# A change to a kernel

A Trainium2 kernel in raw Bass. Each change is traced through the code before it is run; then its result is given, and at the end why.

## The inputs

From the reference program:

~~~python
D_MODEL = 2048
BATCH = 1
SEQ = 256
DEPTH = 2
CHUNK = 64
N_META = 16
N_MIXERS = 2
N_MLA = (DEPTH + N_MIXERS - 1) // N_MIXERS
N_LRU = DEPTH // N_MIXERS
MLA_HEADS = 16
Q_LORA = 512
KV_LORA = 512
QK_NOPE = 128
QK_ROPE = 64
V_HEAD = 128
ROPE_THETA = 10000.0
Q_BLOCK = 128
D_RNN = D_MODEL
RNN_BLOCKS = 16
RNN_BW = D_RNN // RNN_BLOCKS
CONV_W = 4
LRU_C = 8.0
D_FF = -(-8 * D_MODEL // (3 * 256)) * 256
RMS_EPS = 1e-6
NEG_BIG = -1e30
HEAD_DIM = 64
HALF_DIM = HEAD_DIM // 2
N_MIXERS_2 = 4
N_HEADS_PER_MIXER = 8
MIX_WIDTH = N_MIXERS_2 * N_HEADS_PER_MIXER * HEAD_DIM
IN_COLS = 4 * MIX_WIDTH + N_HEADS_PER_MIXER
N_QK_NORMED = 3
DILATED_SEGMENTS = ((128, 1), (512, 4), (2048, 16))
MOBA_BLOCK = 256
MOBA_TOPK = 3
MOBA_Q_CHUNK = 64
NEG = -1e30
SCALE = HEAD_DIM ** -0.5
_drawn_inputs = setup_inputs
def setup_inputs(seed=0):
    out = dict(first_inputs(seed))
    for name, value in second_inputs(seed + 1).items():
        if name != "x":
            out[name + "_2"] = value
    return out
def setup_inputs(seed=0):
    import zlib
    import numpy as np
    out = dict(_drawn_inputs(seed))
    spreads = {}
    factors = {'norm_mix': 4.079,
     'mla_q_norm': 8.0,
     'mla_kv_norm': 8.0,
     'lru_b_gate_a': 8.0,
     'lru_b_gate_x': 8.0,
     'norm_gain_2': 4.891,
     'q_norm_gain_2': 8.0,
     'k_norm_gain_2': 8.0}
    for name, (base, spread) in spreads.items():
        noise = np.random.default_rng([zlib.crc32(name.encode()), seed]).standard_normal(out[name].shape)
        drawn = base * np.exp(spread * noise) if base else spread * noise
        out[name] = __import__('jax').numpy.asarray(drawn.astype(out[name].dtype))
    for name, factor in factors.items():
        out[name] = (out[name] * factor).astype(out[name].dtype)
    return out
~~~

## The kernel

This version passes the check below. Parts that the changes do not touch are left out, as marked.

~~~python
from contextlib import ExitStack
import concourse.bass as bass
import numpy as np
from concourse import mybir
F32 = mybir.dt.float32
F32R = mybir.dt.float32r
ALU = mybir.AluOpType
ACT = mybir.ActivationFunctionType
X = mybir.AxisListType.X
P = 128
D = 2048
KD = D // P
META = 16
SEQ = 256
T = META + SEQ
EPS = 1e-6
NEG = -1e30
CHUNK = 64
Q_LORA = 512
KV_LORA = 512
NC_LORA = Q_LORA // P
HEADS = 16
NOPE = 128
ROPE = 64
QK = NOPE + ROPE
VH = 128
MLA_SCALE = QK ** -0.5
# ... lines 28 to 33 left out
MIX = 2048
SCALE2 = HD ** -0.5
# ... lines 36 to 43 stand in the diff
             ("lam", KD), ("norm_2", 2 * KD), ("qg2", 6), ("kg2", 6), ("fb2", 16)]
    at, n = {}, 0
    for name, size in sizes:
        at[name] = n
        n += size
# ... lines 49 to 55 stand in the diff
        at[name] = (n, n + size)
        n += size
    return at, n
def constant_tables():
    at, n = table_columns()
    out = np.zeros((P, n), np.float32)
    p = np.arange(P)
    def put(name, value):
        out[:, at[name][0]:at[name][1]] = value
# ... lines 65 to 68 left out
    inv = np.float32(1.0) / (np.float32(10000.0) ** (np.arange(0, HD, 2, dtype=np.float32) / np.float32(HD)))
    ang = np.arange(T, dtype=np.float32)[:, None] * inv[None, :].astype(np.float32)
    row = p % HD % (HD // 2)
    sign = np.where(p % HD < HD // 2, -1.0, 1.0)
# ... lines 73 to 82 stand in the diff
        d = q - k
        count = ((d >= 0) & (d <= 128)) * 1 + ((d >= 0) & (d % 4 == 0)) + ((d >= 0) & (d % 16 == 0))
        return np.where(count > 0, np.log(np.maximum(count, 1)), NEG)
    put("dil_mask", two_tiles(dilated))
    put("causal", two_tiles(lambda q, k: np.where(k <= q, 0.0, NEG)))
    k = p[:, None]
    put("stick", np.concatenate([k < np.arange(2 * P)[None, :], k < p[None, :]], 1))
    put("after", p[:, None] > p[None, :])
# ... lines 91 to 97 stand in the diff
    with ExitStack() as ctx:
        sems = {}
        def sem(name):
            sems[name] = ctx.enter_context(nc.semaphore(name))
            return sems[name]
        def sb(name, shape, dt=F32, stack=ctx):
            return stack.enter_context(nc.sbuf_tensor(name, shape, dt))
        h = sb("h", [P, KD, T])
        x_hi = sb("x_hi", [P, KD, T], F32R)
        x_lo = sb("x_lo", [P, KD, T], F32R)
        raw = sb("raw", [P, RAW, SLOT])
        w_hi = sb("w_hi", [P, 2, SLOT], F32R)
        w_lo = sb("w_lo", [P, 2, SLOT], F32R)
        tab = sb("tab", [P, NT])
# ... lines 112 to 117 left out
        with ExitStack() as s:
# ... lines 119 to 121 left out
            kr_raw = sb("kr_raw", [P, T], F32, s)
            kr = sb("kr", [P, T], F32, s)
            rmix = sb("rmix", [P, T], F32, s)
            eps_r = sb("eps_r", [P, T], F32, s)
            mean_eps = sb("mean_eps", [P, T], F32, s)
            qn = sb("qn", [P, 2, T], F32, s)
# ... lines 128 to 140 stand in the diff
            sil = sb("sil", [P, 2, T], F32, s)
            gated = sb("gated", [P, 2, T], F32, s)
# ... lines 143 to 154 left out
        with ExitStack() as s:
# ... lines 156 to 176 left out
            cq = sb("cq", [P, 2, 8], F32, s)
        ps = ctx.enter_context(nc.psum_tensor("ps", [P, 8, 512], F32))
        def tb(name, rows=slice(0, P)):
            a, b = TC[name]
            return tab[rows, a:b]
# ... lines 182 to 188 left out
        lo_half = sem("lo_half")
        slot_half = sem("slot_half")
# ... lines 191 to 194 left out
        lo_made = sem("lo_made")
        slot_done = sem("slot_done")
        pair_free = [sem("pair0_free"), sem("pair1_free")]
# ... lines 198 to 207 left out
        xn_made = sem("xn_made")
        xhi_made = sem("xhi_made")
# ... lines 210 to 228 stand in the diff
        ms_exp = sem("ms_exp")
        ms_rec = sem("ms_rec")
        mp_made = sem("mp_made")
        mpt_made = sem("mpt_made")
        mpt_out = sem("mpt_out")
        mo_made = sem("mo_made")
        mo_hi = sem("mo_hi")
        mo_ready = sem("mo_ready")
# ... lines 237 to 305 left out
                self.n, self.p = n, (p0, p1)
        def after(place, turns, slots=4, blocks=1):
# ... lines 308 to 314 stand in the diff
        LRT = 2
        LWO = after(LRU, 4, 4 * LRT, LRT)
        FFN[1] = after(LWO, 4)
        B2 = after(FFN[1], 2 * (FT + 4))
# ... lines 319 to 349 left out
        def cols(w, k0, kn, col, n=256):
            v = w.rearrange("(k p) n -> p k n", p=P)[:, k0:k0 + kn, :]
            return v[:, :, col:col + n] if isinstance(col, int) else v[:, :, bass.ds(col, n)]
        def slot_view(t, i, kn, n):
            return t[:, i, 0:kn * n].rearrange("p (k n) -> p k n", k=kn)
        def chunk_at(t, c):
            return t[:, c, :] if isinstance(c, int) else t[:, bass.ds(c, 1), :].rearrange("p o t -> p (o t)")
        W8 = 8 * 256
# ... lines 358 to 364 stand in the diff
            def load(n, rn, src, kn, width, first=False):
                if not first:
                    sp.wait_ge(lo_made, n - RAW + 1 + 4 * rn)
                sp.dma_start(slot_view(raw, n % RAW, kn, width), src).then_inc(landed[n % RAW], 16)
# ... lines 369 to 372 left out
            def tokens_in(i):
                sp.dma_start(h[:, 4 * i:4 * i + 4, :], xv[:, 4 * i:4 * i + 4, :]).then_inc(x_in[i], 16)
            tokens_in(0)
            sp.dma_start(vec[:], vecs).then_inc(vecs_in, 16)
            sp.dma_start(slot_view(raw, 0, 8, 256)[:, 0:4, :], cols(mla_w_in, 0, 4, 0)).then_inc(first_in, 16)
            sp.dma_start(slot_view(raw, 0, 8, 256)[:, 4:8, :], cols(mla_w_in, 4, 4, 0)).then_inc(landed[0], 16)
            tokens_in(1)
            load(1, 0, cols(mla_w_in, 0, 8, 256), 8, 256, True)
            tokens_in(2)
            load(2, 0, cols(mla_w_in, 8, 8, 0), 8, 256, True)
            tokens_in(3)
# ... lines 384 to 394 stand in the diff
                        load(place.n + i, r, cols(w, 8 * (i // 2), 8, 512 * r + 256 * (i % 2)), 8, 256)
            def ffn(f):
# ... lines 397 to 456 left out
        def _(pe):
            def use_slot(n, rn, kn, width, k0, a_hi, a_lo, outs, first, last, moving_weights=False, at_chunk=None,
                         more=None):
                hi, lo = slot_view(w_hi, n % 2, kn, width), slot_view(w_lo, n % 2, kn, width)
                half = 4 if kn == 11 else kn // 2
                for k in range(kn):
                    if k == 0:
                        pe.wait_ge(lo_half, n + 1 + 4 * rn)
                    if k == half:
                        mm.then_inc(slot_half, 1)
                        pe.wait_ge(lo_made, n + 1 + 4 * rn)
                    if at_chunk is not None:
                        at_chunk(k0 + k)
                    for out, c in outs:
                        for i, (w, a) in enumerate(((hi, a_hi), (hi, a_lo), (lo, a_hi))):
                            if moving_weights:
                                l, r = a[:, k0 + k, c], w[:, k, :]
                            else:
                                l, r = w[:, k, c], a[:, k0 + k, :]
                            mm = pe.matmul(out, l, r, start=first and k == 0 and i == 0,
                                           stop=last and k == kn - 1 and i == 2)
                if more:
                    mm = more()
                mm.then_inc(slot_done, 1)
            def bank(b, n=T, rows=slice(0, P)):
                return ps[rows, b, 0:n]
            def pair_wait(x, count):
                if not isinstance(count, int) or count > 0:
                    pe.wait_ge(pair_free[x], count)
            def turn(place, rn, rp, kn, a_hi, a_lo, tokens, at_chunk=None, behind=None, values=False,
                     more=None):
                for i in range(4):
                    x, last = i % 2, i >= 2
                    if not last:
                        pair_wait(x, place.p[x] + rp)
# ... lines 492 to 497 left out
            def turns(place, count, kn, a_hi, a_lo, tokens, at_chunk=None, behind=None, add=0):
                turn(place, add, add, kn, a_hi, a_lo, tokens, at_chunk, behind)
                with pe.Fori(1, count) as r:
                    turn(place, r + add, r + add, kn, a_hi, a_lo, tokens)
            def sum_squares(nm, blocks, tokens, b=4, of=acc):
                pe.wait_ge(acc_made, nm.a0 + blocks + 1)
                for i in range(2):
                    mm = pe.matmul(bank(b, tokens), ones[:], of[:, i, 0:tokens], start=i == 0, stop=i == 1)
                mm.then_inc(ss_made, 1)
# ... lines 507 to 510 left out
            xh, xl = x_hi[:, :, :], x_lo[:, :, :]
            swap = tb("swap")
# ... lines 513 to 515 left out
            turn(Place(4, 1, 1), 0, 0, 8, xh, xl, T, behind={1: lambda: sum_squares(N_Q, 2, T, 4)})
            pe.wait_ge(pair_free[0], 2)
# ... lines 518 to 608 stand in the diff
                          normed(nm) if half == 0 else None,
                          {1: lambda: sum_squares(nm, 8, tokens)} if half == 0 else None)
# ... lines 611 to 614 left out
            def lru_turn(r, at_chunk=None):
                turn(LRU, LRT * r, LRT * r, 8, xh, xl, T, at_chunk,
                     {1: lambda: sum_squares(N_MIX1, 8, T)} if at_chunk else None)
                def gates(x):
# ... lines 619 to 621 left out
                    for c in range(2):
                        pe.wait_ge(xc_ready, 2 * x + c + 1 + 4 * r)
                        for g in range(2):
                            at = slice(W8 + P * (2 * c + g), W8 + P * (2 * c + g + 1))
                            hi, lo = w_hi[:, n % 2, at], w_lo[:, n % 2, at]
                            for i, (w, a) in enumerate(((hi, xc_hi), (hi, xc_lo), (lo, xc_hi))):
                                mm = pe.matmul(bank(4 + 2 * c + g), w, a[:, 2 * x + c, :], start=i == 0, stop=i == 2)
# ... lines 629 to 780 left out
        def _(act):
            def hi(n, rn, width, wider=False):
                act.wait_ge(landed[n % RAW], 16 * (n // RAW + 1) + 16 * rn)
                a = first_part(width)
                if n >= 2:
                    act.wait_ge(slot_done if wider else slot_half, n - 1 + 4 * rn)
                act.activation(w_hi[:, n % 2, 0:a], raw[:, n % RAW, 0:a], ACT.Copy).then_inc(hi_half, 1)
                if n >= 2:
                    act.wait_ge(slot_done, n - 1 + 4 * rn)
                act.activation(w_hi[:, n % 2, a:width], raw[:, n % RAW, a:width], ACT.Copy).then_inc(hi_made, 1)
# ... lines 791 to 826 left out
            def turns(place, count, width, read_out=lambda r: nothing, tail=None, add=0, begin=0):
                with act.Fori(begin, count - 1) as r:
                    turn(place, r + add, width, read_out(r), width)
                turn(place, count - 1 + add, width, read_out(count - 1), tail)
# ... lines 831 to 862 left out
            for t, nm in enumerate((N_Q, N_KV)):
                def latents(x):
                    act.wait_ge(slot_done, 4 * t + x + 3)
# ... lines 866 to 870 left out
                    act.sem_inc(pair_free[x], 1)
                if t == 0:
# ... lines 873 to 878 left out
                    act.activation(rmix[:], ps[:, 6, 0:T], ACT.Ln, bias=EPS, scale=1.0 / D).then_inc(ln_made, 1)
                    act.wait_ge(ln_made, N_MIX0.n0 + 1)
                    act.activation(rmix[:], rmix[:], ACT.Exp, scale=-0.5).then_inc(rmix_made, 1)
# ... lines 882 to 887 left out
            def latent_rsqrt(nm):
                act.wait_ge(eps_added, nm.n0)
                act.activation(rstd[:], mean_eps[:], ACT.Ln).then_inc(ln_made, 1)
                act.wait_ge(ln_made, nm.n0 + 1)
# ... lines 892 to 941 stand in the diff
                    turn(place, r, width, squares(r), width)
                hi(place.n + 2, 3, width)
                hi(place.n + 3, 3, width)
# ... lines 945 to 961 left out
            def ffn(f, nm, tokens, next_norm, next_gain):
                for half in range(2):
                    place = up_place(f, half)
                    base = FT * (2 * f + half)
                    def read_out(r):
                        def one(x):
                            if x == 0:
                                act.wait_ge(pair_free[0], place.p[0] + r + 1)
# ... lines 970 to 1180 left out
        def _(dve):
            def lo(n, rn, width):
                a = first_part(width)
                dve.wait_ge(hi_half, n + 1 + 4 * rn)
                dve.tensor_tensor(w_lo[:, n % 2, 0:a], raw[:, n % RAW, 0:a],
                                  w_hi[:, n % 2, 0:a].bitcast(F32), ALU.subtract).then_inc(lo_half, 1)
                dve.wait_ge(hi_made, n + 1 + 4 * rn)
                dve.tensor_tensor(w_lo[:, n % 2, a:width], raw[:, n % RAW, a:width],
                                  w_hi[:, n % 2, a:width].bitcast(F32), ALU.subtract).then_inc(lo_made, 1)
# ... lines 1190 to 1231 left out
            def turns(place, count, width, read_out, tail=None, begin=0):
                with dve.Fori(begin, count - 1) as r:
                    turn(place, r, width, read_out(r), width)
                turn(place, count - 1, width, read_out(count - 1), tail)
            def add_residual(place, tokens, nm=None, add=0, sym=0):
                def of(r):
                    def one(x):
                        dve.wait_ge(slot_done, place.n + x + 3 + 4 * (r + add))
                        hv = h[:, bass.ds(4 * r + 2 * x, 2), T - tokens:T]
                        dve.tensor_tensor(hv, ps[:, 2 * x:2 * x + 2, 0:tokens], hv, ALU.add).then_inc(pair_free[x], 1)
# ... lines 1242 to 1249 left out
            def into_norm(place, width, nm, gain, tokens, begin=0):
                ro = add_residual(place, tokens, nm)
                def scaled_lower(chunks):
                    for c in chunks:
                        dve.wait_ge(xhi_made, nm.hi0 + c + 1)
                        dve.scalar_tensor_tensor(x_lo[:, c, 0:tokens], h[:, c, T - tokens:T], gain(c),
                                                 x_hi[:, c, 0:tokens].bitcast(F32), ALU.mult, ALU.subtract).then_inc(x_ready, 1)
# ... lines 1257 to 1268 left out
                accumulate(nm, 7, tokens)
                scaled_lower(range(12, 16))
# ... lines 1271 to 1280 stand in the diff
            dve.tensor_tensor(vc("norm_2", 0, KD), vc("norm_2", 0, KD), vc("norm_final", 0, KD), ALU.mult).then_inc(gains_made, 1)
            dve.wait_ge(gains_made, 1)
            def mix_lower(chunks):
                for c in chunks:
                    dve.wait_ge(xhi_made, c + 1)
                    dve.scalar_tensor_tensor(x_lo[:, c, :], h[:, c, :], vc("norm_mix", c), x_hi[:, c, :].bitcast(F32),
                                             ALU.mult, ALU.subtract).then_inc(x_ready, 1)
            mix_lower(range(4))
            dve.wait_ge(hi_half, 1)
            dve.tensor_tensor(w_lo[:, 0, 0:W8 // 2], raw[:, 0, 0:W8 // 2], w_hi[:, 0, 0:W8 // 2].bitcast(F32),
                              ALU.subtract).then_inc(lo_half, 1)
            dve.wait_ge(hi_made, 1)
            dve.tensor_tensor(w_lo[:, 0, W8 // 2:W8], raw[:, 0, W8 // 2:W8], w_hi[:, 0, W8 // 2:W8].bitcast(F32),
                              ALU.subtract).then_inc(lo_made, 1)
# ... lines 1295 to 1318 left out
            lo(8, 0, KD * P)
            for x in range(2):
# ... lines 1321 to 1388 stand in the diff
            lo(WO.n + 5, 0, W8)
            wo(0)(1)
# ... lines 1391 to 1393 left out
            def ffn(f, nm, tokens, next_norm, next_gain):
                for half in range(2):
                    place = up_place(f, half)
                    base = FT * (2 * f + half)
                    def read_out(r):
                        def one(x):
                            if x == 0:
                                dve.wait_ge(slot_done, place.n + 3 + 4 * r)
                                dve.wait_ge(rstd_made, nm.n0)
                                dve.tensor_tensor(sil[:, :, 0:tokens], ps[:, 0:2, 0:tokens], rms(tokens),
                                                  ALU.mult).then_inc(pair_free[0], 1)
                                return
                            dve.wait_ge(slot_done, place.n + 4 + 4 * r)
                            dve.tensor_tensor(gated[:, :, 0:tokens], ps[:, 2:4, 0:tokens], rms(tokens),
                                              ALU.mult).then_inc(pair_free[1], 1)
                            dve.wait_ge(pair_free[1], place.p[1] + 1 + r)
                            dve.wait_ge(sil_made, base + 1 + r)
                            dve.tensor_tensor(gated[:, :, 0:tokens], gated[:, :, 0:tokens], sil[:, :, 0:tokens],
                                              ALU.mult).then_inc(gated_made, 1)
                            dve.wait_ge(hidhi_made, base + 1 + r)
                            at = bass.ds(2 * r, 2)
                            dve.tensor_tensor(hid_lo[:, at, 0:tokens], gated[:, :, 0:tokens],
                                              hid_hi[:, at, 0:tokens].bitcast(F32), ALU.subtract).then_inc(hid_ready, 1)
# ... lines 1417 to 1754 left out
def kernel(**inputs):
# ... lines 1756 to 1762 left out
    vecs = np.concatenate([
# ... lines 1764 to 1767 left out
        np.broadcast_to(a["forget_bias_2"].reshape(1, 16), (P, 16))], axis=1)
    assert vecs.shape[1] == vector_columns()[1]
    w_in_2 = a["w_in_2"]
# ... lines 1771 to 1780 stand in the diff
        "w_in_2": w_in_2, "w_out_2": a["w_out_2"],
    }
    arrays = {k: np.ascontiguousarray(v) for k, v in arrays.items()}
# ... lines 1784 to 1786 left out
    build(nc, outT=outT, **aps)
    r = run_bass_kernel_spmd(nc, [{k + "_dram": v for k, v in arrays.items()}], core_ids=[0])
    return np.ascontiguousarray(r.results[0]["outT_dram"].T).reshape(1, SEQ, D)
~~~

## The check

Each version is built for the chip and then run in the instruction-level simulator with its race detector on. The run must end, and the outputs must be finite and agree with the reference within bounds. A version can fail by a data race, a semaphore race, a deadlock, NaN or inf, wrong values, a read of memory that it has not written, or a refusal by the build. The simulator fills memory that was never written with NaN and refuses most reads of bytes that still belong to an earlier tile.

## Change 1, to the kernel above

~~~diff
--- before.py
+++ after.py
@@ -36,8 +36,10 @@
 RAW = 4
 SLOT = 11 * 256
 PASS_SLOTS = 4
-QT = ((0, 0, 128), (80, 0, 256), (144, 64, 272))
-AB = 384
+PAIRS = HEADS // 2
+UQ = 2 * QK
+QT = ((0, 0, 80), (80, 128, 208), (144, 384, 272))
+MS = 656
 def vector_columns():
     sizes = [("norm_mix", 2 * KD), ("norm_ffn", 2 * KD), ("norm_final", KD), ("q_norm", NC_LORA),
              ("kv_norm", NC_LORA), ("conv_w", CONV * KD), ("conv_b", KD), ("b_ga", KD), ("b_gx", KD),
@@ -49,7 +51,7 @@
     return at, n
 def table_columns():
     sizes = [("ident", P), ("ones", P), ("pairs", P), ("swap", P), ("cos", T), ("sin", T),
-             ("mla_mask", AB + T), ("dil_mask", 384), ("causal", 384), ("stick", 384),
+             ("mla_mask", MS), ("dil_mask", 384), ("causal", 384), ("stick", 384),
              ("after", P), ("upto8", P), ("ones8", P)]
     at, n = {}, 0
     for name, size in sizes:
@@ -73,10 +75,10 @@
     put("cos", np.cos(ang).T[row])
     put("sin", np.sin(ang).T[row] * sign[:, None])
     chunk = np.where(np.arange(T) < META, 0, 1 + (np.arange(T) - META) // CHUNK)
-    masks = []
-    for q0, _, keys in QT:
-        masks.append(np.where(chunk[None, :keys] <= chunk[np.minimum(q0 + p, T - 1)][:, None], 0.0, NEG))
-    put("mla_mask", np.concatenate(masks, 1))
+    masks = np.zeros((P, MS), np.float32)
+    for q0, at_key, keys in QT:
+        masks[:, at_key:at_key + keys] = np.where(chunk[None, :keys] <= chunk[np.minimum(q0 + p, T - 1)][:, None], 0.0, NEG)
+    put("mla_mask", masks)
     def two_tiles(f):
         return np.concatenate([f(p[:, None], p[None, :]), f(P + p[:, None], np.arange(2 * P)[None, :])], 1)
     def dilated(q, k):
@@ -91,7 +93,7 @@
     put("upto8", 8.0 * (p[:, None] <= p[None, :]))
     put("ones8", 8.0)
     return out
-def build(nc, xT, vecs, tables, wf, mla_w_in, mla_w_uq, mla_w_ukv, mla_w_o, lru_w_in, lru_y_gates,
+def build(nc, xT, vecs, tables, wf, mla_w_in, mla_w_kr, mla_w_uq, mla_w_ukv, mla_w_o, lru_w_in, lru_y_gates,
           lru_w_o, ffn_w_gu, ffn_w_down, w_in_2, w_out_2, outT):
     VC, NV = vector_columns()
     TC, NT = table_columns()
@@ -128,13 +130,13 @@
             qr_raw = sb("qr_raw", [P, T], F32, s)
             qr = sb("qr", [P, T], F32, s)
             kn = sb("kn", [P, 2, T], F32, s)
-            vT = sb("vT", [P, T], F32, s)
-            vv = sb("vv", [P, 2, 3, VH], F32, s)
+            vT = sb("vT", [P, 2, T], F32, s)
+            vv = sb("vv", [P, 4, 3, VH], F32, s)
             r1 = sb("r1", [P, T], F32, s)
             r2 = sb("r2", [P, T], F32, s)
-            ms = sb("ms", [P, AB + T], F32, s)
-            mpt = sb("mpt", [P, 528], F32, s)
-            mstat = sb("mstat", [P, 3, 4], F32, s)
+            ms = sb("ms", [P, 2, MS], F32, s)
+            mpt = sb("mpt", [P, 2, 528], F32, s)
+            mstat = sb("mstat", [P, 3, 2, 3], F32, s)
         with ExitStack() as s:
             hid_hi = sb("hid_hi", [P, KH, T], F32R, s)
             hid_lo = sb("hid_lo", [P, KH, T], F32R, s)
@@ -210,19 +212,23 @@
         x_ready = sem("x_ready")
         sp_hi = sem("sp_hi")
         sp_ready = sem("sp_ready")
-        rope_padded = sem("rope_padded")
+        pads_made = sem("pads_made")
         kr_rot = sem("kr_rot")
         kr_part = sem("kr_part")
         kr_made = sem("kr_made")
-        qn_made = sem("qn_made")
+        q_done = sem("q_done")
+        qn_out = sem("qn_out")
         qr_out = sem("qr_out")
         q_rot = sem("q_rot")
         r1_made = sem("r1_made")
         qr_made = sem("qr_made")
-        kn_done = sem("kn_done")
+        r2_made = sem("r2_made")
+        k_done = sem("k_done")
+        v_done = sem("v_done")
         kn_out = sem("kn_out")
         vt_out = sem("vt_out")
         v_turned = sem("v_turned")
+        vv_out = sem("vv_out")
         ms_made = sem("ms_made")
         ms_masked = sem("ms_masked")
         ms_max = sem("ms_max")
@@ -308,7 +314,7 @@
             return Place(place.n + turns * slots, place.p[0] + turns * blocks, place.p[1] + turns * blocks)
         IN = Place(0, 0, 0)
         HEAD = Place(9, 3, 2)
-        WO = after(HEAD, HEADS, 2, 1)
+        WO = after(HEAD, PAIRS, 2, 0)
         FT = FH // 256
         FFN = [after(WO, 4), None]
         LRU = after(FFN[0], 2 * (FT + 4))
@@ -358,7 +364,7 @@
         W11 = 11 * 256
         WG = W8 + 4 * P
         def first_part(width):
-            return {W8: 4 * 256, W11: 4 * 256, WG: 4 * 256, 4 * QK: 2 * QK, 4 * 256: 2 * 256}[width]
+            return {W8: 4 * 256, W11: 4 * 256, WG: 4 * 256, 4 * UQ: 2 * UQ}[width]
         block = ctx.enter_context(nc.Block())
         @block.sync
         def _(sp):
@@ -384,11 +390,11 @@
             load(3, 0, cols(mla_w_in, 8, 8, 256), 8, 256, True)
             sp.dma_start(tab[:], tables).then_inc(tables_in, 16)
             latents(1)
-            load(8, 0, cols(mla_w_in, 0, KD, Q_LORA + KV_LORA - ROPE, P), KD, P)
-            with sp.Fori(0, HEADS // 2) as r:
+            load(8, 0, cols(mla_w_kr, 0, KD, 0, P), KD, P)
+            with sp.Fori(0, PAIRS // 2) as r:
                 for i in range(2):
-                    load(HEAD.n + 2 * i, r, cols(mla_w_uq, 0, 4, (2 * r + i) * QK, QK), 4, QK)
-                    load(HEAD.n + 2 * i + 1, r, cols(mla_w_ukv, 0, 4, (2 * r + i) * 256, 256), 4, 256)
+                    load(HEAD.n + 2 * i, r, cols(mla_w_uq, 0, 4, (2 * r + i) * UQ, UQ), 4, UQ)
+                    load(HEAD.n + 2 * i + 1, r, cols(mla_w_ukv, 0, 4, (2 * r + i) * 512, 512), 4, 512)
             def square(place, w, begin=0):
                 with sp.Fori(begin, 4) as r:
                     for i in range(4):
@@ -518,91 +524,136 @@
             use_slot(8, 0, KD, P, 0, xh, xl, [(bank(0), slice(0, P))], True, True)
             sum_squares(N_KV, 2, T, 5)
             pe.wait_ge(tables_in, 16)
-            pe.wait_ge(rope_padded, 6)
+            pe.wait_ge(pads_made, 4)
             pe.wait_ge(pair_free[0], 3)
             pe.matmul(bank(6), swap, kr_raw[:], start=True, stop=True).then_inc(kr_rot, 1)
             cq = (c_hi[:, 0:NC_LORA, :], c_lo[:, 0:NC_LORA, :])
             ck = (c_hi[:, NC_LORA:, :], c_lo[:, NC_LORA:, :])
-            def project(hs, r):
-                pair_wait(0, HEAD.p[0] + hs + 2 * r)
-                use_slot(HEAD.n + 2 * hs, r, 4, QK, 0, *cq,
-                         [(bank(0), slice(0, P)), (bank(1), slice(ROPE, QK))], True, True)
-                if hs == 0:
+            def three_passes(out, w, a, at, rows, first, last):
+                for k in rows:
+                    for i, (wt, x) in enumerate(((w[0], a[0]), (w[0], a[1]), (w[1], a[0]))):
+                        mm = pe.matmul(out, wt[:, k, at:at + P], x[:, k, :], start=first and k == rows[0] and i == 0,
+                                       stop=last and k == rows[-1] and i == 2)
+                return mm
+            def project(hs, r, begins=False):
+                n = HEAD.n + 2 * hs
+                w = slot_view(w_hi, n % 2, 4, UQ), slot_view(w_lo, n % 2, 4, UQ)
+                if begins:
+                    pe.wait_ge(pair_free[1], HEAD.p[1])
+                else:
+                    pe.wait_ge(vv_out, hs + 2 * r)
+                pe.wait_ge(lo_half, n + 1 + 4 * r)
+                three_passes(bank(2), w, cq, 0, (0, 1), True, False)
+                pe.wait_ge(lo_made, n + 1 + 4 * r)
+                three_passes(bank(2), w, cq, 0, (2, 3), False, True).then_inc(q_done, 1)
+                three_passes(bank(3), w, cq, P, (0, 1, 2, 3), True, True).then_inc(q_done, 1)
+                if begins:
+                    pe.wait_ge(pair_free[0], HEAD.p[0])
+                else:
+                    pe.wait_ge(mo_ready, 2 * hs - 1 + 4 * r)
+                three_passes(bank(0), w, cq, 2 * P, (0, 1), True, False).then_inc(slot_half, 1)
+                three_passes(bank(0), w, cq, 2 * P, (2, 3), False, True).then_inc(slot_done, 1)
+                n = n + 1
+                w = slot_view(w_hi, n % 2, 4, 512), slot_view(w_lo, n % 2, 4, 512)
+                if begins:
                     pe.wait_ge(x_ready, N_KV.hi0 + NC_LORA)
-                pair_wait(1, HEAD.p[1] + hs + 2 * r)
-                n = HEAD.n + 2 * hs + 1
-                hi, lo = slot_view(w_hi, n % 2, 4, 256), slot_view(w_lo, n % 2, 4, 256)
-                passes = ((hi, ck[0]), (hi, ck[1]), (lo, ck[0]))
-                for k in range(4):
-                    if k % 2 == 0:
-                        pe.wait_ge((lo_half, lo_made)[k // 2], n + 1 + 4 * r)
-                    for i, (w, a) in enumerate(passes):
-                        mm = pe.matmul(bank(2), w[:, k, 0:P], a[:, k, :], start=k == 0 and i == 0, stop=k == 3 and i == 2)
-                mm.then_inc(kn_done, 1)
+                pe.wait_ge(lo_half, n + 1 + 4 * r)
+                three_passes(bank(1), w, ck, 0, (0, 1), True, False)
+                pe.wait_ge(lo_made, n + 1 + 4 * r)
+                three_passes(bank(1), w, ck, 0, (2, 3), False, True).then_inc(k_done, 1)
                 pe.wait_ge(qr_out, hs + 1 + 2 * r)
-                pe.matmul(bank(1), swap, qr_raw[:], start=True, stop=True).then_inc(q_rot, 1)
-                for k in range(4):
-                    if k == 2:
-                        mm.then_inc(slot_half, 1)
-                    for i, (w, a) in enumerate(passes):
-                        mm = pe.matmul(bank(3), w[:, k, P:2 * P], a[:, k, :], start=k == 0 and i == 0, stop=k == 3 and i == 2)
-                mm.then_inc(slot_done, 1)
+                pe.matmul(bank(0), swap, qr_raw[:], start=True, stop=True).then_inc(q_rot, 1)
+                if not begins:
+                    pe.wait_ge(ms_masked, hs + 2 * r)
+                three_passes(bank(4), w, ck, 2 * P, (0, 1, 2, 3), True, True).then_inc(k_done, 1)
+                pe.wait_ge(qn_out, 2 * hs + 2 + 4 * r)
+                three_passes(bank(2), w, ck, P, (0, 1, 2, 3), True, True).then_inc(v_done, 1)
+                three_passes(bank(3), w, ck, 3 * P, (0, 1), True, False).then_inc(slot_half, 1)
+                three_passes(bank(3), w, ck, 3 * P, (2, 3), False, True).then_inc(slot_done, 1)
             def turn_values(hs, r):
-                pe.wait_ge(vt_out, hs + 1 + 2 * r)
-                for tt in range(3):
-                    tn = min(P, T - P * tt)
-                    mm = pe.transpose(ps[0:tn, 3, VH * tt:VH * tt + VH], vT[:, P * tt:P * tt + tn], tb("ident"))
-                mm.then_inc(v_turned, 1)
-            def scores(hs, r):
-                u = hs % 2
-                if hs == 0:
+                for x in range(2):
+                    pe.wait_ge(vt_out, 2 * hs + x + 1 + 4 * r)
+                    for tt in range(3):
+                        tn = min(P, T - P * tt)
+                        mm = pe.transpose(ps[0:tn, 2 + x, VH * tt:VH * tt + VH], vT[:, x, P * tt:P * tt + tn], tb("ident"))
+                    mm.then_inc(v_turned, 1)
+            def scores(hs, r, begins=False):
+                if begins:
                     pe.wait_ge(kr_made, 1)
-                pe.wait_ge(qr_made, hs + 1 + 2 * r)
-                pe.wait_ge(kn_out, hs + 1 + 2 * r)
-                for i, (q0, _, keys) in enumerate(QT):
-                    out = (ps[:, 4, 0:128], ps[:, 4, 128:384], ps[:, 5, 0:T])[i]
-                    pe.matmul(out, qn[:, u, q0:q0 + P], kn[:, u, 0:keys], start=True, stop=False)
-                    mm = pe.matmul(out, qr[:, q0:q0 + P], kr[:, 0:keys], start=False, stop=True)
+                    pe.wait_ge(qr_made, 1)
+                pe.wait_ge(kn_out, 2 * hs + 2 + 4 * r)
+                def out(x, i):
+                    return (ps[:, 4 + 2 * x, 0:80], ps[:, 4 + 2 * x, 128:336], ps[:, 5 + 2 * x, 0:T])[i]
+                def nope(x, i, start):
+                    q0, _, keys = QT[i]
+                    return pe.matmul(out(x, i), qn[:, x, q0:q0 + P], kn[:, x, 0:keys], start=start, stop=not start)
+                def rope(x, i, start):
+                    q0, _, keys = QT[i]
+                    rows = slice(ROPE * x, ROPE * x + ROPE)
+                    return pe.matmul(out(x, i), qr[rows, q0:q0 + P], kr[rows, 0:keys], start=start, stop=not start)
+                for x in range(2):
+                    nope(x, 0, True)
+                    nope(x, 2, True)
+                for i in (0, 2, 1):
+                    for x in range(2):
+                        rope(x, i, i == 1)
+                for x in range(2):
+                    mm = nope(x, 1, False)
                 mm.then_inc(ms_made, 1)
-            def turn_probs(hs, r):
-                pe.wait_ge(mo_ready, hs + 1 + 2 * r)
+            def turn_probs(hs, r, banks):
                 pe.wait_ge(mp_made, hs + 1 + 2 * r)
                 idn = TC["ident"][0]
-                for i, (q0, _, keys) in enumerate(QT):
-                    n_q = min(P, QT[1][0]) if i == 0 else P
-                    base = (0, 128, 384)[i]
-                    for kt in range(-(-keys // P)):
-                        n = min(P, keys - P * kt)
-                        out = (ps[0:n, 6, q0:q0 + n_q], ps[0:n, 6, T + q0 - 80:T + q0 - 80 + n_q], ps[0:n, 7, 384:512])[kt]
-                        mm = pe.transpose(out, ms[0:n_q, base + P * kt:base + P * kt + n], tab[0:n_q, idn:idn + n_q])
-                mm.then_inc(mpt_made, 1)
-            def values(hs, r):
-                u = hs % 2
-                pe.wait_ge(mpt_out, hs + 1 + 2 * r)
-                pe.wait_ge(pair_free[1], HEAD.p[1] + hs + 1 + 2 * r)
-                pe.matmul(ps[:, 7, 0:T], vv[:, u, 0, :], mpt[:, 0:T], start=True, stop=False)
-                pe.matmul(ps[:, 7, 80:T], vv[:, u, 1, :], mpt[:, T:T + 192], start=False, stop=False)
-                pe.matmul(ps[:, 7, 208:T], vv[:, u, 2, :], mpt[:, 464:528], start=False,
-                          stop=True).then_inc(mo_made, 1)
-            def head_step(hs, r):
+                for x in range(2):
+                    for i, (q0, at_key, keys) in enumerate(QT):
+                        n_q = QT[1][0] if i == 0 else P
+                        for kt in range(-(-keys // P)):
+                            n = 16 if kt == 2 else P
+                            out = (ps[0:n, banks[x], q0:q0 + n_q], ps[0:n, banks[x], T + q0 - 80:T + q0 - 80 + n_q],
+                                   ps[0:n, 5 + 2 * x, 384:512])[kt]
+                            mm = pe.transpose(out, ms[0:n_q, x, at_key + P * kt:at_key + P * kt + n],
+                                              tab[0:n_q, idn:idn + n_q])
+                    mm.then_inc(mpt_made, 1)
+            def values(hs, r, banks):
+                for x in range(2):
+                    u = 2 * (hs % 2) + x
+                    pe.wait_ge(mpt_out, 2 * hs + x + 1 + 4 * r)
+                    out = ps[:, banks[x], 0:T]
+                    pe.matmul(out, vv[:, u, 0, :], mpt[:, x, 0:T], start=True, stop=False)
+                    pe.matmul(out[:, 80:T], vv[:, u, 1, :], mpt[:, x, T:T + 192], start=False, stop=False)
+                    pe.matmul(out[:, 208:T], vv[:, u, 2, :], mpt[:, x, 464:528], start=False,
+                              stop=True).then_inc(mo_made, 1)
+            def pair_step(hs, r, ends=False):
                 project(hs, r)
-                turn_probs(hs - 1, r)
+                pe.wait_ge(qr_made, hs + 1 + 2 * r)
+                pe.wait_ge(kn_out, 2 * hs + 1 + 4 * r)
+                turn_probs(hs - 1, r, (0, 1))
                 scores(hs, r)
+                if ends:
+                    values(hs - 1, r, (0, 1))
                 turn_values(hs, r)
-                values(hs - 1, r)
+                if not ends:
+                    values(hs - 1, r, (0, 1))
             pe.wait_ge(x_ready, N_Q.hi0 + NC_LORA)
-            project(0, 0)
-            scores(0, 0)
+            project(0, 0, True)
+            scores(0, 0, True)
             turn_values(0, 0)
-            with pe.Fori(0, HEADS // 2 - 1) as r:
-                head_step(1, r)
-                head_step(2, r)
-            head_step(HEADS - 1, 0)
-            def all_heads(k):
+            with pe.Fori(0, PAIRS // 2 - 1) as r:
+                pair_step(1, r)
+                pair_step(2, r)
+            pair_step(PAIRS - 1, 0, True)
+            def last_pair(k):
+                if k == KD - 5:
+                    values(PAIRS - 1, 0, (5, 7))
+                if k == KD - 2:
+                    pe.wait_ge(mo_ready, HEADS)
                 if k == KD - 1:
                     pe.wait_ge(mo_ready, HEADS + 1)
-            turns(WO, 4, 8, xh, xl, T, all_heads,
-                  {0: lambda: turn_probs(HEADS - 1, 0), 1: lambda: values(HEADS - 1, 0)})
+            def turn_last():
+                pe.wait_ge(ms_masked, PAIRS)
+                turn_probs(PAIRS - 1, 0, (4, 6))
+            pe.wait_ge(mo_ready, HEADS - 1)
+            pe.wait_ge(vv_out, PAIRS)
+            turns(WO, 4, 8, xh, xl, T, last_pair, {1: turn_last})
             def ffn(f, nm, tokens):
                 for half in range(2):
                     turns(up_place(f, half), FT, 8, x_hi[:, :, 0:tokens], x_lo[:, :, 0:tokens], tokens,
@@ -892,50 +943,67 @@
                 act.activation(rstd[:], rstd[:], ACT.Exp, scale=-0.5).then_inc(rstd_made, 1)
             latent_rsqrt(N_Q)
             upper(N_Q, NC_LORA, c_hi[:, 0:NC_LORA, :], T)
-            hi(HEAD.n, 0, 4 * QK)
+            hi(HEAD.n, 0, 4 * UQ)
             latent_rsqrt(N_KV)
             upper(N_KV, NC_LORA, c_hi[:, NC_LORA:, :], T)
-            hi(HEAD.n + 1, 0, 4 * 256)
-            def probs_out(hs, r):
-                act.wait_ge(mpt_made, hs + 1 + 2 * r)
-                act.activation(mpt[:, 0:464], ps[:, 6, 0:464], ACT.Copy)
-                act.activation(mpt[0:16, 464:528], ps[0:16, 7, 448:512], ACT.Copy).then_inc(mpt_out, 1)
+            hi(HEAD.n + 1, 0, W8)
+            def probs_out(hs, r, banks=(0, 1)):
+                for x in range(2):
+                    act.wait_ge(mpt_made, 2 * hs + x + 1 + 4 * r)
+                    act.activation(mpt[:, x, 0:464], ps[:, banks[x], 0:464], ACT.Copy)
+                    act.activation(mpt[0:16, x, 464:528], ps[0:16, 5 + 2 * x, 448:512], ACT.Copy).then_inc(mpt_out, 1)
             def exps(hs, r):
                 act.wait_ge(ms_max, hs + 1 + 2 * r)
-                for i, (a, b) in enumerate(((0, 128), (128, 384), (384, 656))):
-                    e = act.activation(ms[:, a:b], ms[:, a:b], ACT.Exp, bias=mstat[:, 0, i:i + 1], accum_out=mstat[:, 1, i:i + 1])
+                for x in range(2):
+                    for i, (_, at_key, keys) in enumerate(QT):
+                        two = ms[:, x, at_key:at_key + keys]
+                        e = act.activation(two, two, ACT.Exp, bias=mstat[:, 0, x, i:i + 1], accum_out=mstat[:, 1, x, i:i + 1])
                 e.then_inc(ms_exp, 1)
-            def head_result(hs, r):
-                act.wait_ge(mo_made, hs + 1 + 2 * r)
-                dst = chunk_at(x_hi, hs if isinstance(r, int) else 2 * r + hs)
-                act.activation(dst, ps[:, 7, 0:T], ACT.Copy).then_inc(mo_hi, 1)
-            def head_step(hs, r, widths=(4 * QK, 4 * 256)):
-                u = hs % 2
+            def pair_result(hs, r, banks=(0, 1)):
+                for x in range(2):
+                    act.wait_ge(mo_made, 2 * hs + x + 1 + 4 * r)
+                    act.activation(chunk_at(x_hi, 2 * hs + x + 4 * r), ps[:, banks[x], 0:T], ACT.Copy).then_inc(mo_hi, 1)
+            def values_out(hs, r):
+                for x in range(2):
+                    u = 2 * (hs % 2) + x
+                    act.wait_ge(v_turned, 2 * hs + x + 1 + 4 * r)
+                    act.activation(vv[:, u, 0:2, :], ps[:, 2 + x, 0:2 * VH].rearrange("p (a v) -> p a v", a=2), ACT.Copy)
+                    v = act.activation(vv[0:16, u, 2, :], ps[0:16, 2 + x, 2 * VH:3 * VH], ACT.Copy)
+                v.then_inc(vv_out, 1)
+            def pair_step(hs, r, widths=(4 * UQ, W8)):
+                for x in range(2):
+                    act.wait_ge(q_done, 2 * hs + x + 1 + 4 * r)
+                    act.activation(qn[:, x, :], ps[:, 2 + x, 0:T], ACT.Copy).then_inc(qn_out, 1)
                 hi(HEAD.n + 2 * hs + 2, r, widths[0], widths[0] == W8)
-                act.wait_ge(slot_done, HEAD.n + 2 * hs + 1 + 4 * r)
-                act.activation(qn[:, u, :], ps[:, 0, 0:T], ACT.Copy).then_inc(qn_made, 1)
-                act.wait_ge(kn_done, hs + 1 + 2 * r)
-                act.activation(kn[:, u, :], ps[:, 2, 0:T], ACT.Copy).then_inc(kn_out, 1)
-                hi(HEAD.n + 2 * hs + 3, r, widths[1], widths[1] == W8)
-                act.wait_ge(slot_done, HEAD.n + 2 * hs + 2 + 4 * r)
-                act.activation(vT[:], ps[:, 3, 0:T], ACT.Copy).then_inc(vt_out, 1)
+                for x in range(2):
+                    act.wait_ge(k_done, 2 * hs + x + 1 + 4 * r)
+                    act.activation(kn[:, x, :], ps[:, (1, 4)[x], 0:T], ACT.Copy).then_inc(kn_out, 1)
+                for x in range(2):
+                    if x == 0:
+                        act.wait_ge(v_done, hs + 1 + 2 * r)
+                    else:
+                        act.wait_ge(slot_done, HEAD.n + 2 * hs + 2 + 4 * r)
+                    act.activation(vT[:, x, :], ps[:, 2 + x, 0:T], ACT.Copy).then_inc(vt_out, 1)
                 if hs > 0:
                     probs_out(hs - 1, r)
-                act.wait_ge(v_turned, hs + 1 + 2 * r)
-                act.activation(vv[:, u, 0:2, :], ps[:, 3, 0:2 * VH].rearrange("p (a v) -> p a v", a=2), ACT.Copy)
-                act.activation(vv[0:16, u, 2, :], ps[0:16, 3, 2 * VH:3 * VH], ACT.Copy).then_inc(pair_free[1], 1)
+                hi(HEAD.n + 2 * hs + 3, r, widths[1])
+                if widths[0] == W8:
+                    pair_result(hs - 1, r)
+                    values_out(hs, r)
+                else:
+                    values_out(hs, r)
+                    if hs > 0:
+                        pair_result(hs - 1, r)
                 exps(hs, r)
-                if hs > 0:
-                    head_result(hs - 1, r)
-            head_step(0, 0)
-            with act.Fori(0, HEADS // 2 - 1) as r:
-                head_step(1, r)
-                head_step(2, r)
-            head_step(HEADS - 1, 0, (W8, W8))
+            pair_step(0, 0)
+            with act.Fori(0, PAIRS // 2 - 1) as r:
+                pair_step(1, r)
+                pair_step(2, r)
+            pair_step(PAIRS - 1, 0, (W8, W8))
             hi(WO.n + 2, 0, W8)
-            probs_out(HEADS - 1, 0)
             hi(WO.n + 3, 0, W8)
-            head_result(HEADS - 1, 0)
+            probs_out(PAIRS - 1, 0, (4, 6))
+            pair_result(PAIRS - 1, 0, (5, 7))
             def into_norm(place, width, nm, gain, tokens, begin=0):
                 squares = squares_of(place, nm, tokens)
                 with act.Fori(begin, 3) as r:
@@ -1271,10 +1339,10 @@
             def rms(tokens):
                 return rstd[:, 0:tokens].unsqueeze(1).broadcast_to([P, 2, tokens])
             dve.memset(ones[:], 1.0).then_inc(ones_made, 1)
-            for t in (kr_raw, kr, qr_raw, qr):
-                dve.memset(t[0:64, :], 0.0).then_inc(rope_padded, 1)
-            dve.memset(vv[:, :, 2, :], 0.0).then_inc(rope_padded, 1)
-            dve.memset(mpt[:, 464:528], 0.0).then_inc(rope_padded, 1)
+            dve.memset(vv[:, :, 2, :], 0.0).then_inc(pads_made, 1)
+            dve.memset(mpt[:, :, 464:528], 0.0).then_inc(pads_made, 1)
+            dve.memset(ms[:, :, 80:128], 0.0).then_inc(pads_made, 1)
+            dve.memset(ms[:, :, 336:384], 0.0).then_inc(pads_made, 1)
             clear(N_MIX0)
             dve.sem_inc(mo_ready, 1)
             dve.wait_ge(vecs_in, 16)
@@ -1321,68 +1389,71 @@
                 accumulate(N_KV, x, T)
             norm(N_Q, cr[:, 0:NC_LORA, :], NC_LORA, lambda c: vc("q_norm", c),
                  c_hi[:, 0:NC_LORA, :], c_lo[:, 0:NC_LORA, :], T)
-            lo(HEAD.n, 0, 4 * QK)
+            lo(HEAD.n, 0, 4 * UQ)
             dve.wait_ge(slot_done, 9)
             dve.wait_ge(rmix_made, 1)
-            dve.tensor_tensor(kr_raw[64:P, :], ps[64:P, 0, 0:T], rmix[64:P, :], ALU.mult).then_inc(pair_free[0], 1)
+            dve.tensor_tensor(kr_raw[:], ps[:, 0, 0:T], rmix[:], ALU.mult).then_inc(pair_free[0], 1)
             latent_mean(N_KV, 5)
             norm(N_KV, cr[:, NC_LORA:, :], NC_LORA, lambda c: vc("kv_norm", c),
                  c_hi[:, NC_LORA:, :], c_lo[:, NC_LORA:, :], T)
-            lo(HEAD.n + 1, 0, 4 * 256)
-            top = slice(64, P)
+            lo(HEAD.n + 1, 0, W8)
             dve.wait_ge(tables_in, 16)
-            cosq, sinq = tb("cos", top), tb("sin", top)
+            cosq, sinq = tb("cos"), tb("sin")
             dve.wait_ge(pair_free[0], 3)
-            dve.tensor_tensor(r1[top, :], kr_raw[top, :], cosq, ALU.mult).then_inc(kr_part, 1)
+            dve.tensor_tensor(r1[:], kr_raw[:], cosq, ALU.mult).then_inc(kr_part, 1)
             dve.wait_ge(kr_rot, 1)
-            dve.tensor_tensor(r2[top, :], ps[top, 6, 0:T], sinq, ALU.mult).then_inc(kr_part, 1)
+            dve.tensor_tensor(r2[:], ps[:, 6, 0:T], sinq, ALU.mult).then_inc(kr_part, 1)
             dve.wait_ge(kr_part, 2)
-            dve.tensor_tensor(kr[top, :], r1[top, :], r2[top, :], ALU.add).then_inc(kr_made, 1)
-            def head_result(hs, r):
-                dve.wait_ge(mo_hi, hs + 1 + 2 * r)
-                k = hs if isinstance(r, int) else 2 * r + hs
-                dve.tensor_tensor(chunk_at(x_lo, k), ps[:, 7, 0:T], chunk_at(x_hi, k).bitcast(F32),
-                                  ALU.subtract).then_inc(mo_ready, 1)
-            def head_step(hs, r, widths=(4 * QK, 4 * 256)):
+            dve.tensor_tensor(kr[:], r1[:], r2[:], ALU.add).then_inc(kr_made, 1)
+            def pair_result(hs, r, banks=(0, 1)):
+                for x in range(2):
+                    k = 2 * hs + x + 4 * r
+                    dve.wait_ge(mo_hi, k + 1)
+                    dve.tensor_tensor(chunk_at(x_lo, k), ps[:, banks[x], 0:T], chunk_at(x_hi, k).bitcast(F32),
+                                      ALU.subtract).then_inc(mo_ready, 1)
+            def pair_step(hs, r, widths=(4 * UQ, W8)):
                 dve.wait_ge(slot_done, HEAD.n + 2 * hs + 1 + 4 * r)
-                dve.tensor_copy(qr_raw[top, :], ps[top, 1, 0:T]).then_inc(qr_out, 1)
+                dve.tensor_copy(qr_raw[:], ps[:, 0, 0:T]).then_inc(qr_out, 1)
                 dve.wait_ge(qr_out, hs + 1 + 2 * r)
-                dve.tensor_tensor(r1[top, :], qr_raw[top, :], cosq, ALU.mult).then_inc(r1_made, 1)
+                dve.tensor_tensor(r1[:], qr_raw[:], cosq, ALU.mult).then_inc(r1_made, 1)
                 lo(HEAD.n + 2 * hs + 2, r, widths[0])
                 dve.wait_ge(q_rot, hs + 1 + 2 * r)
-                dve.wait_ge(qn_made, hs + 1 + 2 * r)
-                dve.tensor_tensor(r2[top, :], ps[top, 1, 0:T], sinq, ALU.mult).then_inc(pair_free[0], 1)
-                dve.wait_ge(pair_free[0], HEAD.p[0] + hs + 1 + 2 * r)
+                dve.tensor_tensor(r2[:], ps[:, 0, 0:T], sinq, ALU.mult).then_inc(r2_made, 1)
                 dve.wait_ge(r1_made, hs + 1 + 2 * r)
-                dve.tensor_tensor(qr[top, :], r1[top, :], r2[top, :], ALU.add).then_inc(qr_made, 1)
+                dve.wait_ge(r2_made, hs + 1 + 2 * r)
+                dve.tensor_tensor(qr[:], r1[:], r2[:], ALU.add).then_inc(qr_made, 1)
                 lo(HEAD.n + 2 * hs + 3, r, widths[1])
                 dve.wait_ge(ms_made, hs + 1 + 2 * r)
                 ma = TC["mla_mask"][0]
-                dve.scalar_tensor_tensor(ms[:, 0:AB], ps[:, 4, 0:AB], MLA_SCALE, tab[:, ma:ma + AB],
-                                         ALU.mult, ALU.add)
-                dve.scalar_tensor_tensor(ms[:, AB:AB + T], ps[:, 5, 0:T], MLA_SCALE, tab[:, ma + AB:ma + AB + T],
-                                         ALU.mult, ALU.add).then_inc(ms_masked, 1)
+                for i, (_, at_key, keys) in enumerate(QT):
+                    at = (0, 128, 0)[i]
+                    mask = tab[:, ma + at_key:ma + at_key + keys].unsqueeze(1).broadcast_to([P, 2, keys])
+                    m = dve.scalar_tensor_tensor(ms[:, :, at_key:at_key + keys], ps[:, 4 + i // 2:8:2, at:at + keys], MLA_SCALE,
+                                                 mask, ALU.mult, ALU.add)
+                m.then_inc(ms_masked, 1)
                 dve.wait_ge(ms_masked, hs + 1 + 2 * r)
-                for i, (a, b) in enumerate(((0, 128), (128, 384), (384, 656))):
-                    mx = dve.tensor_reduce(mstat[:, 0, i:i + 1], ms[:, a:b], X, ALU.max, negate=True)
+                for i, (_, at_key, keys) in enumerate(QT):
+                    mx = dve.tensor_reduce(mstat[:, 0, :, i], ms[:, :, at_key:at_key + keys], X, ALU.max, negate=True)
                 mx.then_inc(ms_max, 1)
+                if hs > 0:
+                    pair_result(hs - 1, r)
                 dve.wait_ge(ms_exp, hs + 1 + 2 * r)
-                dve.reciprocal(mstat[:, 2, 0:3], mstat[:, 1, 0:3]).then_inc(ms_rec, 1)
+                dve.reciprocal(mstat[:, 2], mstat[:, 1]).then_inc(ms_rec, 1)
                 dve.wait_ge(ms_rec, hs + 1 + 2 * r)
-                for i, (a, b) in enumerate(((0, 128), (128, 384), (384, 656))):
-                    mp = dve.tensor_scalar(ms[:, a:b], ms[:, a:b], mstat[:, 2, i:i + 1], None, ALU.mult)
+                for i, (_, at_key, keys) in enumerate(QT):
+                    both = ms[:, :, at_key:at_key + keys]
+                    rec = mstat[:, 2, :, i].unsqueeze(2).broadcast_to([P, 2, keys])
+                    mp = dve.tensor_tensor(both, both, rec, ALU.mult)
                 mp.then_inc(mp_made, 1)
-                if hs > 0:
-                    head_result(hs - 1, r)
-            head_step(0, 0)
-            with dve.Fori(0, HEADS // 2 - 1) as r:
-                head_step(1, r)
-                head_step(2, r)
-            head_step(HEADS - 1, 0, (W8, W8))
+            pair_step(0, 0)
+            with dve.Fori(0, PAIRS // 2 - 1) as r:
+                pair_step(1, r)
+                pair_step(2, r)
+            pair_step(PAIRS - 1, 0, (W8, W8))
             clear(N_FFN0)
             lo(WO.n + 2, 0, W8)
             lo(WO.n + 3, 0, W8)
-            head_result(HEADS - 1, 0)
+            pair_result(PAIRS - 1, 0, (5, 7))
             wo = add_residual(WO, T, N_FFN0)
             lo(WO.n + 4, 0, W8)
             wo(0)(0)
@@ -1771,10 +1842,13 @@
     wf = w_in_2[:, :, 4 * MIX:].reshape(2 * KD, P, 8).transpose(1, 0, 2).reshape(P, -1)
     y = a["lru_w_in"][0][D // 2:, D:].reshape(KD // 2, P, 8, 256).transpose(1, 2, 0, 3).reshape(P, 8, -1)
     gates = np.stack([a["lru_w_gate_a"][0], a["lru_w_gate_x"][0]], axis=1).transpose(2, 0, 1, 3).reshape(P, 8, -1)
+    q = a["mla_w_uq"][0].reshape(Q_LORA, PAIRS, 2, QK)
+    uq = np.concatenate([q[..., :NOPE].reshape(Q_LORA, PAIRS, -1), q[..., NOPE:].reshape(Q_LORA, PAIRS, -1)], axis=2)
+    kr = a["mla_w_in"][0][:, Q_LORA + KV_LORA:]
     arrays = {
         "xT": np.concatenate([a["meta_tokens"], a["x"][0]], axis=0).T,
         "vecs": vecs, "tables": constant_tables(), "wf": wf,
-        "mla_w_in": a["mla_w_in"][0], "mla_w_uq": a["mla_w_uq"][0], "mla_w_ukv": a["mla_w_ukv"][0],
+        "mla_w_in": a["mla_w_in"][0], "mla_w_kr": np.concatenate([kr, kr], axis=1), "mla_w_uq": uq.reshape(Q_LORA, -1), "mla_w_ukv": a["mla_w_ukv"][0],
         "mla_w_o": a["mla_w_o"][0], "lru_w_in": a["lru_w_in"][0],
         "lru_y_gates": np.concatenate([y, gates], axis=2),
         "lru_w_o": a["lru_w_o"][0], "ffn_w_gu": a["ffn_w_gu"], "ffn_w_down": a["ffn_w_down"],
~~~

### Trace

1. The hunks, in order.
 - Constants: `PAIRS`=8, `UQ`=384, new `QT`, `MS`=656 in place of `AB`.
 - Mask table: still 656 columns, with pads at 80:128 and 336:384.
 - Arguments: new `mla_w_kr`.
 - SBUF: `vT`, `vv`, `ms`, `mpt`, `mstat` doubled for two heads.
 - Semaphores: `pads_made`, `q_done`, `qn_out`, `r2_made`, `k_done`, `v_done`, `vv_out`.
 - `WO` = slot 25, pair counts the same as `HEAD`'s, (3, 2). `first_part` gets `4 * UQ`.
 - Loads: 4 slots a trip, 4 trips.
 - PE: `project`, `turn_values`, `scores`, `turn_probs`, `values` over pairs, in all eight banks. `last_pair` and `turn_last` finish the last pair.
 - ACT and DVE: the matching pair steps, pads and 3-D operands.
 - Host: reordered `uq`, doubled `kr`.

2. Shapes and weights. One `uq` slot is 4·384 = 1536, with first part 768 = rows k 0 and 1. One `ukv` slot is 4·512 = 2048 = `W8`, with first part 1024 = rows 0 and 1. Both fit `SLOT` 2816. The columns `0`, `P`, `2 * P` of a pair are nope 0, nope 1 and both ropes, as the host concatenates them. For `ukv` the order is k0, v0, k1, v1, and `project` reads offsets 0, 2P for k and P, 3P for v. These agree.

3. Slot counts. Pair 0 uses slots 9 and 10, pair 7 uses 23 and 24, and `WO.n` is 25. `slot_half` for `uq` follows all of banks 2 and 3 and rows 0, 1 of bank 0. For `ukv` it follows everything but rows 2, 3 of v1. Both halves are free when announced. ACT's `hi(HEAD.n + 2 * hs + 2, ...)` needs count 10+2hs, which is the current `uq` slot. This closes.

4. Do the transposes read unwritten `ms`? i=0 reads 0:128 with 80:128 cleared, i=1 reads 128:384 with 336:384 cleared, and i=2 ends at 656. `pe.wait_ge(pads_made, 4)` covers the four memsets. `mpt` columns 464:528 are queries 208 to 271. The third transposes put query 208 at column 384+64 = 448, which is where ACT reads. Closed.

5. Accumulation in banks 4 and 6. Does opening group i=1 spoil group i=0? The order is nope 0, nope 2, rope 0, rope 2, rope 1 with start, nope 1. Group 0 is finished before the second start clears the bank's bits. The 64-row rope matmuls of x=0 and x=1 go to different banks (4/5 against 6/7), so the row-tile rule of the Trainium skill's "PSUM — Partial Sum Buffer" is kept. Closed.

6. Banks 0 to 3. `mo_ready` starts at 1 from `dve.sem_inc(mo_ready, 1)`. `project(hs)` waits for 2hs−1, meaning 2(hs−1) heads, exactly those `values` has issued so far, so banks 0 and 1 are free. Banks 2 and 3 wait on `vv_out` ≥ hs, then on `qn_out` ≥ 2hs+2, then on `vt_out`. `turn_probs` into banks 0 and 1 follows `qr_made` (bank 0 read) and `kn_out` 2hs+1 (bank 1 read). Bank 4 for k1 waits on `ms_masked` ≥ hs. All closed.

7. Reuse of SBUF. `ms` of pair hs is written after `ms_made`, which lies behind `turn_probs(hs-1)` on PE, where MATMULs complete in order. `mpt` is rewritten after the next `mpt_made`, behind the previous `values`. `vv` alternates on hs%2, and the middle trip (r=1, hs=1, 2) keeps the parity. Closed.

8. Deadlock. ACT turns the last pair round: `pair_result(6)` then `values_out(7)`. PE with `ends=True` issues `values(6)` then `turn_values(7)`, so the orders match. In an ordinary step both sides take turned values first. DVE's `pair_result(hs - 1, r)` stands before its wait on `ms_exp`, and ACT gives `mo_hi` before `exps`. No cycle appears.

9. Banks 5 and 7. The third key tile goes to `ps[0:n, 5 + 2 * x, 384:512]`. ACT drains it with `act.activation(mpt[0:16, x, 464:528], ps[0:16, 5 + 2 * x, 448:512], ACT.Copy).then_inc(mpt_out, 1)`. Next on PE is `scores(hs, r)`, which writes `ps[:, 5 + 2 * x, 0:T]`. Which wait holds it behind that drain?
 - `scores` waits only on `kn_out` ≥ 2hs+2+4r (and on `kr_made` and `qr_made` in the first pair).
 - On ACT, `kn_out` is given before the two `vT` copies, and `probs_out` follows those copies. So `kn_out` says nothing of `mpt_out`.
 - For hs=1, r=0: PE finishes the transposes of pair 0 (`mpt_made` 2) and starts `nope(0, 2, True)` in bank 5. ACT, released by `mpt_made` 1, first copies 464 columns of bank 0, then reads bank 5, then bank 1 and bank 7.
 - The first PE wait on `mpt_out` is in `values`, after `scores`.
 Nothing orders the read of bank 5 with the matmul into bank 5, nor the pair in bank 7.

10. Are the disjoint columns (448:512 against 0:272) enough? The Trainium skill's "PSUM — Partial Sum Buffer" says that two engines in one bank and 32-partition quadrant collide even at disjoint columns, a TensorE write against a ScalarE read included. ACT reads partitions 0 to 15, quadrant 0, and the matmul writes all 128 partitions. The old `turn_probs` began with `pe.wait_ge(mo_ready, hs + 1 + 2 * r)`, which kept its writes at bank 7 columns 384:512 off the result reads at 0:272. The old scores used banks 4 and 5 while the drain read 6 and 7. The new order loses that separation in every step from pair 1 to pair 7.

11. The tail. `turn_probs(PAIRS - 1, 0, (4, 6))` also puts third tiles in banks 5 and 7, but `values` for x waits on `mpt_out` of that x before writing bank 5+2x, so this place is ordered. Whether `at_chunk` runs for one or both column halves is in left-out lines. A second run would repeat `values`; the printed code does not settle it.

12. Operands. `ps[:, 4 + i // 2:8:2, ...]` picks banks 4, 6 or 5, 7, and is the only PSUM input of its DVE instruction. The broadcast mask and `rec` lie in SBUF. `mstat[:, 0, :, i]` receives [P, 2] from a [P, 2, keys] reduction. These are legal.

13. Space. Growth per partition is 1088 + 3072 + 2624 + 2112 bytes plus a few for `mstat`, near 9 KiB, in a scope that ends before the next opens. The total depends on left-out allocations (lines 112 to 117 and 119 to 121), so it cannot be formed. A refusal stays possible and would come first.

14. Weighing. Slots, shapes, masks and turn order hold. The one fault in printed lines is the unordered pair of step 9: ACT's drain of banks 5 and 7 beside the score matmuls, first at pair 1. It is a bank conflict rather than an overlap of bytes, so it depends on the detector judging PSUM by bank. The forecast is a data race in PSUM. Space is the second risk.

Verdict before the run: it fails with a data race (chance of passing: 37 in 100).

### Result

The version failed with a data race.

~~~text
PsumBankConflict: PSUM bank conflict (core 0): Activation READ(ps) and the earlier PE WRITE(ps) both use PSUM bank 5, partitions 0-31, and nothing orders them: the earlier instruction is PE instruction #641 and engine Activation is only synchronized with PE instructions through #633.
Prior Instruction I-1771 :  PE Matmult out=[dt.float32@ps_set+2560:[[4096, 128], [1, 272]]] in=[dt.float32@kn_set:[[544, 128], [1, 272]], dt.float32@qn_set+144:[[544, 128], [1, 128]]] start_tensor_calc=True stop_tensor_calc=False tile_size=(128, 128) tile_position=(0, 0) 
Current Instruction I-16498 : ACT Activation out=[dt.float32@mpt_set+464:[[1056, 16], [1, 64]]] in=[dt.float32@ps_set+3008:[[4096, 16], [1, 64]], 0, 1, 0] func=ActivationFunctionType.Copy  update:S[mpt_out]++1
~~~

## Trying a fix

Step 9 found it. PE #641 is `nope(0, 2, True)`, 272 columns of bank 5 from `ps_set+2560`; the Activation read at `ps_set+3008`, column 448, is the drain in `probs_out`. ACT is synchronized only through #633. A wait for both `mpt_out` increments before `scores` covers banks 5 and 7.

~~~diff
--- before.py
+++ after.py
@@ -628,4 +628,5 @@
                 pe.wait_ge(kn_out, 2 * hs + 1 + 4 * r)
                 turn_probs(hs - 1, r, (0, 1))
+                pe.wait_ge(mpt_out, 2 * hs + 4 * r)
                 scores(hs, r)
                 if ends:
~~~

Pair hs-1 brings `mpt_out` to 2hs+4r, so both drains precede the new scores. ACT reaches them after copies fed by `project` and `turn_probs`, all issued earlier, so no cycle appears. No space is added. The main risk is hidden behind the first fault: the tail, where `last_pair` would issue `values` twice if left-out lines call it for both column halves, or another bank pair. Chance of passing: 77 in 100.

The patched version passed the check.

The run confirms that `pe.wait_ge(mpt_out, 2 * hs + 4 * r)` closes the conflict in the pair steps and that no second fault lay behind it, the last pair's tail included; the patched version was not run on a chip. The patch cures the fault and leaves banks and turns as changed. It gives up an overlap: the `nope(x, 0, True)` matmuls, in banks 4 and 6, now also wait for the drains.

## Why change 1 failed

The deciding rule comes from the message and from the Trainium skill's PSUM page: two engines in one bank and 32-partition quadrant collide even at disjoint columns. Before the change the scores and the drain needed no wait between them, because they used different banks. A chip would be harmed whenever the two overlap in time: error status and wrong data (not run).

The trace in hindsight. The forecast was right. Step 9 decided it, with step 10 supplying the bank and quadrant rule. One small false step: step 1 calls `mstat` "doubled for two heads", but `[P, 3, 4]` to `[P, 3, 2, 3]` is 12 to 18 values a partition. Step 13's sum of growth holds (8896 bytes without `mstat`), and its open doubt is settled, since the version was built and run. Step 11 rested on left-out lines about `at_chunk`; the patched version keeps `last_pair` unchanged and passed, so no failure comes of it.

To carry over. When a change moves matmul outputs into a PSUM bank that another engine still drains, find the wait that puts the next matmul behind that drain, counting by bank and 32-partition quadrant even where the columns are disjoint.
